# A change to a kernel

A Trainium2 kernel in raw Bass. Each change is traced through the code before it is run; then its result is given, and at the end why.

## The inputs

From the reference program:

~~~python
D_MODEL = 1024
BATCH = 1
SEQ = 256
DEPTH = 2
CTX_LEN = 256
GRID_W = 64
N_HEADS = 8
HEAD_DIM = 64
ATT_W = N_HEADS * HEAD_DIM
WIN_ROWS = 8
WIN_COLS = 16
HY_W = 512
HY_ORDER = 2
HY_SHORT = 3
HY_EMB = 33
HY_BANDS = (HY_EMB - 1) // 2
HY_FILT = 64
HY_DECAY_TARGET = 1e-2
HY_FAST_PCT = 0.3
HY_SLOW_PCT = 1.5
HY_MAX_DECAY = math.log(HY_DECAY_TARGET) / HY_FAST_PCT
HY_MIN_DECAY = math.log(HY_DECAY_TARGET) / HY_SLOW_PCT
HY_DECAY_SHIFT = 0.05
PROJ_W = 3 * ATT_W + 3 * HY_W + 2 * D_MODEL
D_FF = 2816
N_EXPERTS = 8
TOP_K = 2
N_DENSE = (DEPTH + 1) // 2
N_MOE = DEPTH // 2
N_MOD = 6
EPS = 1e-6
kernel_name = "hybrid_na_hyena_moe_dit_block"
_drawn_inputs = setup_inputs
def setup_inputs(seed: int = 0) -> dict:
    key = jax.random.key(seed)
    ks = jax.random.split(key, 32)
    f32 = jnp.float32
    def nrm(k, shape, s):
        return s * jax.random.normal(k, shape, f32)
    D = D_MODEL
    return {
        'x': nrm(ks[0], (BATCH, SEQ, D), 1.0),
        'c': nrm(ks[1], (BATCH, D), 1.0),
        'ctx': nrm(ks[2], (BATCH, CTX_LEN, D), 1.0),
        'c_ctx': nrm(ks[3], (D,), 1.0),
        'w_mod': nrm(ks[4], (DEPTH, D, N_MOD * D), 0.5 * D ** -0.5),
        'b_mod': nrm(ks[5], (DEPTH, N_MOD * D), 0.02),
        'norm1_g': 1.0 + nrm(ks[6], (DEPTH, D), 0.02),
        'norm2_g': 1.0 + nrm(ks[7], (DEPTH, D), 0.02),
        'w_in': nrm(ks[8], (DEPTH, D, PROJ_W), D ** -0.5),
        'rpb': nrm(ks[9], (DEPTH, N_HEADS, 2 * WIN_ROWS - 1, 2 * WIN_COLS - 1), 0.1),
        'hy_conv_w': nrm(ks[10], (DEPTH, HY_SHORT, 3 * HY_W), HY_SHORT ** -0.5),
        'hy_conv_b': nrm(ks[11], (DEPTH, 3 * HY_W), 0.02),
        'hy_w1': nrm(ks[12], (DEPTH, HY_EMB, HY_FILT), HY_EMB ** -0.5),
        'hy_b1': nrm(ks[13], (DEPTH, HY_FILT), 0.1),
        'hy_w2': nrm(ks[14], (DEPTH, HY_FILT, HY_FILT), HY_FILT ** -0.5),
        'hy_b2': nrm(ks[15], (DEPTH, HY_FILT), 0.1),
        'hy_w3': nrm(ks[16], (DEPTH, HY_FILT, HY_ORDER * HY_W), 0.05 * HY_FILT ** -0.5),
        'hy_freq': 1.0 + nrm(ks[17], (DEPTH, 2, HY_FILT), 0.02),
        'hy_bias': nrm(ks[18], (DEPTH, HY_ORDER, HY_W), 0.5),
        'w_pa': nrm(ks[19], (DEPTH, ATT_W, D), ATT_W ** -0.5),
        'w_pb': nrm(ks[20], (DEPTH, HY_W, D), HY_W ** -0.5),
        'w_o': nrm(ks[21], (DEPTH, D, D), D ** -0.5),
        'ffn_w1': nrm(ks[22], (N_DENSE, D, D_FF), D ** -0.5),
        'ffn_w3': nrm(ks[23], (N_DENSE, D, D_FF), D ** -0.5),
        'ffn_w2': nrm(ks[24], (N_DENSE, D_FF, D), D_FF ** -0.5),
        'moe_router': nrm(ks[25], (N_MOE, D, N_EXPERTS), D ** -0.5),
        'moe_w1': nrm(ks[26], (N_MOE, N_EXPERTS, D, D_FF), D ** -0.5),
        'moe_w3': nrm(ks[27], (N_MOE, N_EXPERTS, D, D_FF), D ** -0.5),
        'moe_w2': nrm(ks[28], (N_MOE, N_EXPERTS, D_FF, D), D_FF ** -0.5),
        'final_g': 1.0 + nrm(ks[29], (D,), 0.02),
    }
def setup_inputs(seed=0):
    import zlib
    import numpy as np
    out = dict(_drawn_inputs(seed))
    spreads = {}
    factors = {'norm1_g': 6.966,
     'norm2_g': 15.917,
     'rpb': 48.185,
     'hy_conv_b': 8.0,
     'hy_b1': 3.435,
     'hy_b2': 2.899,
     'hy_freq': 8.0,
     'final_g': 8.87}
    for name, (base, spread) in spreads.items():
        noise = np.random.default_rng([zlib.crc32(name.encode()), seed]).standard_normal(out[name].shape)
        drawn = base * np.exp(spread * noise) if base else spread * noise
        out[name] = __import__('jax').numpy.asarray(drawn.astype(out[name].dtype))
    for name, factor in factors.items():
        out[name] = (out[name] * factor).astype(out[name].dtype)
    return out
~~~

## The kernel

This version passes the check below. Parts that the changes do not touch are left out, as marked.

~~~python
import math
from contextlib import ExitStack
import numpy as np
import concourse.bass as bass
from concourse import mybir
F32 = mybir.dt.float32
R32 = mybir.dt.float32r
U32 = mybir.dt.uint32
ALU = mybir.AluOpType
ACT = mybir.ActivationFunctionType
AX = mybir.AxisListType.X
P = 128
D = 1024
DK = D // P
L = 256
TOK = 2 * L
PROJ = 5120
ATT_W, HY_W = 512, 512
OFF_U, OFF_GA, OFF_GB = 1536, 3072, 4096
HEADS, HD = 8, 64
GRID, WIN = 64, 16
RPB_R, RPB_C = 15, 31
FF = 2816
FK = FF // P
NE = 8
BLK = 256
NB = FF // BLK
NFFT = 384
BINS = 128
HALF = 64
EPS = 1e-6
SCALE = HD ** -0.5
NEG = -1e30
MAGIC = 1.5 * 2.0 ** 23
TWO_PI_PARTS = (6.28125, 0.0019350051879882812, 3.0199157663446036e-07)
PI_CLIP = 3.1415925
HTB = (1, 2, 3, 0)
SMALL = (("cc", 2 * DK), ("ident", P), ("b_mod", 96), ("norm1_g", 2 * DK), ("norm2_g", 2 * DK),
         ("final_g", DK), ("hy_conv_w", 72), ("hy_conv_b", 24), ("hy_bias", 16), ("moe_router", DK * 8))
SMALL_AT = {name: sum(c for _, c in SMALL[:i]) for i, (name, _) in enumerate(SMALL)}
N_SMALL = sum(c for _, c in SMALL)
POS_AT, FW1_AT, FW2_AT, FB_AT, N_MLP = 0, 256, 384, 448, 452
MOD_U, U_U, QKV_U, MERGE_U, WO_U, UP_U, DOWN_U = 24, 6, 6, 16, 4, 22, 16
MRING = 4
MCH = 48
# ... lines 46 to 51 stand in the diff
CAP, GRP = 96, 32
ROUNDS = 3
FF_W = (256, 256, 192)
UNIT_KB = 8
SLOTS_KB = (48, 56, 64, 72, 80, 88, 96, 108, 116, 163, 171, 0, 8, 16)
EARLY_SLOTS = 11
RING = len(SLOTS_KB)
GATHERS = ((0, 1), (2, 3, 4), (5, 6, 7))
GATHER_STEPS = (4, 8, 8)
GATHER_AT = {es[0]: i_ for i_, es in enumerate(GATHERS)}
GATHER_OF = {e_: i_ for i_, es in enumerate(GATHERS) for e_ in es}
SEQ = []
for e_ in range(8):
    SEQ += [(e_, "up1", 0), (e_, "up3", 0)] + [(e_ - 1, "down", 2)] * (e_ > 0)
    SEQ += [(e_, "up1", 1), (e_, "up3", 1), (e_, "down", 0), (e_, "up1", 2), (e_, "up3", 2), (e_, "down", 1)]
SEQ.append((7, "down", 2))
def units_of(kind, r):
    return 3 if kind == "down" and r == 2 else 4
FIRST = {s_: sum(units_of(*q_[1:]) for q_ in SEQ[:i_]) for i_, s_ in enumerate(SEQ)}
N_EXPERT_UNITS = sum(units_of(*q_[1:]) for q_ in SEQ)
def unit_bases():
    base, n = [{}, {}], 0
    for l in range(2):
        stages = [("u", U_U), ("qkv", QKV_U), ("merge", MERGE_U), ("wo", WO_U)]
        if l == 0:
            stages += [("up", UP_U), ("down", DOWN_U)]
        for name, count in stages:
            base[l][name] = n
            n += count
    return base, n
def build(nc, t, out):
    base, n_units = unit_bases()
    top = ExitStack()
    with top:
        def sem(name):
            return top.enter_context(nc.semaphore(name))
        def sb(stack, name, shape, dt=F32):
            return stack.enter_context(nc.sbuf_tensor(name, shape, dt))
        X = sb(top, "x_residual", [P, DK, TOK])
        small = sb(top, "small_inputs", [P, N_SMALL])
        def part_of(name, spec=None, **sizes):
            a = SMALL_AT[name]
            ap = small[:, a:a + dict(SMALL)[name]]
            return ap.rearrange(spec, **sizes) if spec else ap
        cvec = part_of("cc", "p (k s) -> p k s", s=2)
        ident = part_of("ident")
        bmod = part_of("b_mod")
        g1 = part_of("norm1_g", "p (l k) -> p l k", l=2)
        g2 = part_of("norm2_g", "p (l k) -> p l k", l=2)
        gf = part_of("final_g")
        cw = part_of("hy_conv_w", "p (l j m) -> p l j m", l=2, j=3)
        cb = part_of("hy_conv_b", "p (l m) -> p l m", l=2)
        hyb = part_of("hy_bias", "p (l o c) -> p l o c", l=2, o=2)
        router = part_of("moe_router", "p (k e) -> p k e", k=DK)
        ones = sb(top, "ones", [P, P])
        eps = sb(top, "eps", [P, 1])
        unused = sb(top, "unused", [P, 1])
        svec = sb(top, "svec", [P, DK, P // MRING])
        mod = sb(top, "modulation", [P, 2 * MCH, 2])
        na1 = sb(top, "norm1_scale", [P, DK, 2])
        na2 = sb(top, "norm2_scale", [P, DK, 2])
        rs = sb(top, "rms", [P, TOK])
        mrow = rs[:, 0:BLK]
        sq = sb(top, "squares", [P, 2, TOK])
        act1 = sb(top, "filter_act", [P, L])
        PS = top.enter_context(nc.psum_tensor("psum", [P, 8, 512], F32))
        st = ExitStack()
        raw = sb(st, "raw_units", [P, 2, 2048])
        WH = sb(st, "units_hi", [P, 2, 2048], R32)
        WL = sb(st, "units_lo", [P, 2, 2048], R32)
        m1 = ExitStack()
        mring = sb(m1, "mod_units", [P, MRING, 2048])
# ... lines 124 to 146 left out
        taps = place("filter_taps", 67, [P, 2, 2, HY_W])
# ... lines 148 to 233 left out
        md_row, md_tr, md_out = sem("md_row"), sem("md_turn"), sem("md_out")
# ... lines 235 to 265 left out
        def mslot(l, i, n):
            if (l, i) == (1, MTRIPS - 1):
# ... lines 268 to 286 left out
        pooled = [0, 6, 6, 6, 0, 0]
        adds_before = [sum(c - 1 for c in pooled[:q] if c) for q in range(6)]
# ... lines 289 to 310 left out
        def mod_rows_out(l, i):
            return PS[:, 6 if (l, i) == (1, MTRIPS - 1) else MODB, 0:BLK]
        def mod_turn_out(l, i):
            return PS[:, 6, BLK:2 * BLK] if (l, i) == (1, MTRIPS - 1) else PS[:, MTB, 0:BLK]
# ... lines 315 to 320 left out
        def _(sp):
# ... lines 322 to 333 left out
            for l in range(2):
# ... lines 335 to 355 left out
                else:
                    with sp.Fori(0, U_U // 2) as i:
                        for s in range(2):
                            free(b["u"] + 2 * i + s)
                            sp.wait_ge(n_pe, 8 * 2 + pooled[2])
# ... lines 361 to 380 left out
                    with sp.Fori(0, NB) as i:
                        for s, w in enumerate(("ffn_w1", "ffn_w3")):
                            free(b["up"] + 2 * i + s)
                            load(0, s, raw[:, s, :], unit(t[w], i))
                    def down_loads(i):
                        for s in range(2):
                            free(b["down"] + 2 * i + s)
                            load(0, s, raw[:, s, 0:11 * P], unit(t["ffn_w2"], 2 * i + s))
                    with sp.Fori(0, DK) as i:
                        down_loads(i)
            sp.wait_ge(unit_done, base[1]["wo"])
            sp.wait_ge(m_lo, 8)
            for n in range(MRING):
                sp.dma_start(mslot(1, MTRIPS - 1, n), t["w_mod"][1][MOD_U - MRING + n]).then_inc(m2_in[n], 16)
            def experts(g):
                for e, kind, r in SEQ:
                    for u in range(units_of(kind, r)):
                        n = unit_at(g, e, kind, r) + u
                        if n >= RING:
                            sp.wait_ge(e_use, n - RING + 1)
                        elif n == LATE_MOD_SLOT:
                            sp.wait_ge(md_pe, 2 * MOD_U)
                        elif n == EARLY_SLOTS:
                            sp.wait_ge(lo_done, n_units)
                            sp.wait_ge(unit_done, n_units)
                        if kind == "down":
                            into, src = ering[n % RING][:], t["moe_w2"][e, 4 * r + u]
                        elif r < 2:
                            into, src = ering[n % RING][:], t["moe_" + kind][e, 4 * r + u]
                        else:
                            into, src = ering[n % RING][:, 0:8 * FF_W[2]], t["moe_" + kind + "_rest"][e, u]
                        sp.dma_start(into, src).then_inc(e_in[n % RING], 16)
            experts(0)
            sp.wait_ge(flag_ready, 1)
            with sp.If(sp.value_load(overi[0:1, 0:1], min_val=0, max_val=1) == 1):
                experts(1)
                experts(2)
            for i in range(4):
                sp.wait_ge(o_ready, 2 * i + 2)
                sp.dma_start(out[2 * i * P:(2 * i + 2) * P].rearrange("(k p) t -> p k t", p=P),
                             X[:, 2 * i:2 * i + 2, L:TOK]).then_inc(out_done, 16)
            sp.wait_ge(out_done, 64)
        @block.gpsimd
        def _(pool):
            def load(dst, src, s):
                pool.dma_start(dst, src).then_inc(s, 16)
            load(small[:], t["small"], consts_in)
            def dft_loads():
                load(dftf[:], t["dftf"], dft_in)
                load(dfti[:], t["dfti"], dft_in)
            def square_add(q, k):
                c0 = norm_c0[q]
                pool.wait_ge(n_sq, 8 * q + k + 1)
                if k == 1 and q > 1:
                    pool.wait_ge(n_pe, 8 * q)
                if k > 1:
                    pool.wait_ge(n_add, adds_before[q] + k - 1)
                one = sq[:, 0, c0:TOK] if k == 1 else square_sum(q)
                nc.gpsimd.tensor_tensor(square_sum(q), one, sq[:, k % 2, c0:TOK], ALU.add).then_inc(n_add, 1)
            def mod1_loads(i):
                for n in range(MRING):
                    pool.wait_ge(md_pe, MOD_U + MRING * i + n - MRING + 1)
                    load(mring[:, n, :], t["w_mod"][1][MRING * i + n], m1_in[n])
            for l in range(2):
                if l == 1:
                    load(decays[1][:], t["decay"], tap_in[1])
                    load(dftks[1][:], t["dftk"], tap_in[1])
                    pool.wait_ge(unit_done, base[0]["down"])
                    mod1_loads(0)
                    for k in range(1, MTRIPS - 1):
# ... lines 451 to 460 stand in the diff
                pool.wait_ge(y_lo, (2 if l == 0 else 3))
                load(mask[:], t["mask"], bias_in)
                load(bias[:], t["rpb"][l], bias_in)
                for k in range(1, pooled[2 * l + 1]):
                    square_add(2 * l + 1, k)
            pool.wait_ge(unit_done, base[1]["wo"])
            load(tri[:], t["tri"], bias_in)
            load(iot[:], t["iota"], bias_in)
        @block.scalar
        def _(act):
            A = nc.scalar.activation
            def hi(u, s, half, n=2048):
                act.wait_ge(raw_in[s], 16 * half + 16)
                if not isinstance(u, int) or u >= 2:
                    act.wait_ge(unit_done, u - 1)
                A(WH[:, s, 0:n], raw[:, s, 0:n], ACT.Copy).then_inc(hi_done, 1)
            def gate_hi(u, i, j):
                act.wait_ge(raw_in[0], 16 * (u // 2) + 16)
                if j == 0:
                    act.wait_ge(half_done, i)
                else:
                    act.wait_ge(unit_done, u - 1)
                to, of = (w.rearrange("p (k j f) -> p k j f", j=2, f=P)[:, :, j, :] for w in (WH[:, 0, :], raw[:, 0, :]))
                A(to, of, ACT.Copy).then_inc(hi_done if j else half_hi, 1)
            def ahead_loop(b, i, stride, n):
                u0 = b + n + 2
                hi(u0 + stride * i, n % 2, u0 // 2 + (stride // 2) * i)
            def norm_square(q, k):
                c0 = norm_c0[q]
                if q >= 4:
                    if k >= 4:
                        act.wait_ge(n_pe, 8 * q + k - 3)
                    A(last_square(k), X[:, k, L:TOK], ACT.Square).then_inc(n_sq, 1)
                    return
                if 2 <= k < pooled[q] + 2:
                    act.wait_ge(n_add, adds_before[q] + max(1, k - 2))
                elif 8 * q + k >= 2:
                    act.wait_ge(n_pe, 8 * q + k - 1)
                slot = k % 2
                A(sq[:, slot, c0:TOK], X[:, k, c0:TOK], ACT.Square).then_inc(n_sq, 1)
            def root_table():
                A(unused[:], eps[:, 0:1], ACT.Sqrt)
            def norm_root(q):
                c0 = norm_c0[q]
                act.wait_ge(n_pe, 8 * q + 8)
                A(rs[:, c0:TOK], PS[:, 0 if q >= 4 else 7, c0:TOK], ACT.Sqrt, bias=eps[:, 0:1], scale=1.0 / D).then_inc(n_rt, 1)
            def norm_hi(q, shift, hh, first=0, count=2 * DK):
                mb = MCH * (q // 2) + shift * DK
                todo = norm_items(q)
                for j in range(first, min(first + count, len(todo))):
                    k, s = todo[j]
                    it = items_before[q] + j
                    act.wait_ge(n_t, it + 1)
                    dst = hh[:, k, 0:L] if q == 3 else hh[:, k, s * L:(s + 1) * L]
                    A(dst, sq[:, it % 2, 0:L], ACT.Identity,
                      bias=mod[:, mb + k, s:s + 1]).then_inc(n_hi, 1)
            def spectrum_out(l, q):
                act.wait_ge(f_pe, 7 * l + 4 + q)
                o, g = q // 3, q % 3
                bins = PS[:, spectrum_bank(l, q), :]
                if g == 0:
                    A(spec[:, o, 0, :], bins, ACT.Copy)
                    A(spec[:, o, 2, :], bins, ACT.Copy).then_inc(f_ac, 1)
                elif g == 1:
                    A(spec[:, o, 1, :], bins, ACT.Identity, scale=dftks[l][:, 0, 6 * HALF:6 * HALF + 1])
                    act.wait_ge(f_ac, 6 * l + 4 + q)
                    A(spec[0:1, o, 2, :], bins[0:1, :], ACT.Copy).then_inc(f_ac, 1)
                else:
                    A(spec[0:HALF, o, 3, :], bins[0:HALF, :], ACT.Copy)
                    A(spec[HALF:BINS, o, 3, :], bins[0:HALF, :], ACT.Copy)
# ... lines 531 to 790 left out
        def _(dve):
# ... lines 792 to 815 left out
            def mod_row(l, i):
                dve.wait_ge(md_pe, MOD_U * l + MRING * i + MRING)
                V_.tensor_copy(mod_rows(l, i), mod_rows_out(l, i)).then_inc(md_row, 1)
            def mod_out(l, i):
                dve.wait_ge(md_tr, MTRIPS * l + i + 1)
                m = bass.ds(MCH * l + 2 * MRING * i, 2 * MRING)
                turned = mod_turn_out(l, i).rearrange("p (j n x) -> p n j x", j=2, n=MRING)[:, :, :, 0:2]
                TT(mod[:, m, :].rearrange("p (n j) s -> p n j s", j=2), turned,
                   bmod[:, m].rearrange("p (n j) -> p n j", j=2).unsqueeze(3).to_broadcast([P, MRING, 2, 2]),
                   ALU.add).then_inc(md_out, 1)
            def mod_both(l, i):
                mod_row(l, i)
                mod_out(l, i)
# ... lines 829 to 860 left out
            for l in range(2):
# ... lines 862 to 875 left out
                if l == 0:
# ... lines 877 to 883 left out
                    mod_row(0, 1)
                    lo(0, 0)
                    mod_out(0, 1)
                    dve.wait_ge(md_out, 2)
# ... lines 888 to 896 left out
                for n in range(U_U):
# ... lines 898 to 911 left out
                    if l == 0 and n < LATE_TRIP - 2:
                        mod_row(0, 2 + n)
                    if l == 0 and 1 <= n < LATE_TRIP - 1:
                        mod_out(0, 1 + n)
                if l == 0:
                    dve.wait_ge(md_out, LATE_TRIP)
# ... lines 918 to 995 left out
                        V_.tensor_reduce(nmax[:, n % 32:n % 32 + 1], S[:, n % 2, 0:width], AX, ALU.max,
                                         negate=True).then_inc(a_sc, 1)
                    if m >= 2 and m - 2 < len(steps) and steps[m - 2][1] == HEADS - 1:
                        n = att_n + m - 2
                        dve.wait_ge(a_ex, n + 1)
                        r0 = (n + 1 - HEADS) % 32
                        link(V_.reciprocal(rsum[:, r0:r0 + HEADS], psums[:, r0:r0 + HEADS]))
                        V_.tensor_copy(rs[:].rearrange("p (h d) -> p h d", h=HEADS),
                                       rsum[:, r0:r0 + HEADS].unsqueeze(2).to_broadcast([P, HEADS, HD])).then_inc(a_rb, 1)
                    if m >= 3 and m - 3 < len(steps) and steps[m - 3][1] == HEADS - 1:
                        dve.wait_ge(a_o, (att_n + m - 2) // 2)
                        link(V_.tensor_copy(ON[:], PS[:, 7, :]))
                        dve.wait_ge(a_ot, att_q + 1)
                        TT(ON[:], ON[:], PS[:, 6, :], ALU.mult).then_inc(a_on, 1)
                    if m >= 4 and steps[m - 4][1] == HEADS - 1:
                        qc = steps[m - 4][0]
                        dve.wait_ge(a_hi, att_q + 1)
                        TT(OAL[:, :, qc * P:(qc + 1) * P], ON[:].rearrange("p (c q) -> p c q", c=4),
                           OAH[:, :, qc * P:(qc + 1) * P].bitcast(F32), ALU.subtract).then_inc(a_lo, 1)
                        att_q += 1
                    i, r = divmod(m, per_pair)
                    if r == 0 and 1 <= i <= 4:
                        dve.wait_ge(g_sig, 4 * l + i)
                        dve.wait_ge(unit_done, b["merge"] + 2 * i)
                        STT(part[:, 2 * i - 2:2 * i, c0:TOK], sq[:, :, c0:TOK], 1.0, PS[:, 2:4, c0:TOK], ALU.add, ALU.mult).then_inc(g_part, 1)
                        merge_lo(2 * i + 1)
                    if r == half_at and i < 4:
                        gate_lo(b["merge"] + 2 * i + 2, 7 * l + i + 1, 0)
                    if r == low_at and i < 4:
                        gate_lo(b["merge"] + 2 * i + 2, 7 * l + i + 1, 1)
                att_n += len(steps)
                for i in range(4):
                    u = b["merge"] + 8 + 2 * i
                    sg, bank = sgs[i % 2], 4 * (i % 2)
                    if i < 3:
                        gate_lo(u + 2, 7 * l + 5 + i, 0)
                        gate_lo(u + 2, 7 * l + 5 + i, 1)
                    else:
                        merge_lo(16)
                    dve.wait_ge(m_sig, 4 * l + i + 1)
                    dve.wait_ge(unit_done, u + 2)
                    link(STT(sg[:, :, c0:TOK], sg[:, :, c0:TOK], 1.0, PS[:, bank + 2:bank + 4, c0:TOK], ALU.add, ALU.mult))
                    TT(sg[:, :, c0:TOK], sg[:, :, c0:TOK], part[:, 2 * i:2 * i + 2, c0:TOK], ALU.add).then_inc(m_sum, 1)
                    merge_lo(8 + 2 * i + 3)
                    dve.wait_ge(m_hi, 4 * l + i + 1)
                    STT(ML[:, 2 * i:2 * i + 2, c0:TOK], sg[:, :, c0:TOK], 0.5, MH[:, 2 * i:2 * i + 2, c0:TOK].bitcast(F32),
                        ALU.mult, ALU.subtract).then_inc(m_lo, 1)
                for n in range(WO_U):
                    dve.wait_ge(unit_done, b["wo"] + n + 1)
                    for j in range(2):
                        for s in range(l, 2):
                            m = 2 * n + j
                            cols = slice(s * L, (s + 1) * L)
                            last = STT(X[:, m, cols], PS[:, 2 * (n % 2) + j, cols], mod[:, MCH * l + GATE1 * DK + m, s:s + 1],
                                       X[:, m, cols], ALU.mult, ALU.add)
                    last.then_inc(evac, 1)
                    if l == 0 or n < 2:
                        lo(b["wo"] + n + 2, n % 2)
                norm_reciprocal(2 * l + 1)
                if l == 0:
                    norm_lo(1, SHIFT2, na2, HH, HL)
                    for credit in (up_mid, up_lo):
                        dve.nop().then_inc(credit, 1)
                    mod_both(0, LATE_TRIP)
                    with dve.Fori(0, NB) as i:
                        lo(b["up"] + 2 * i + 2, 0)
                        lo(b["up"] + 2 * i + 3, 1)
                        dve.wait_ge(up_silu, i + 2)
                        dve.wait_ge(unit_done, b["up"] + 2 * i + 2)
                        TT(sq[:, :, :], sq[:, :, :], PS[:, 2:4, :], ALU.mult).then_inc(up_mid, 1)
                        dve.wait_ge(up_hi, i + 1)
# ... lines 1067 to 1078 stand in the diff
                        for s in range(2):
                            cols = slice(s * L, (s + 1) * L)
                            last = STT(X[:, m, cols], PS[:, m % 2, cols], mod[:, GATE2 * DK + m, s:s + 1],
# ... lines 1082 to 1087 stand in the diff
                    mod_row(1, MTRIPS - 1)
            def tokens_lo(hf):
                for c in range(2):
                    dve.wait_ge(h_ev, 2 * hf + c + 1)
                    TT(HTL[:, c, hf * 512:(hf + 1) * 512], PS[:, HTB[2 * hf + c], :],
                       HTH[:, c, hf * 512:(hf + 1) * 512].bitcast(F32), ALU.subtract).then_inc(h_lo, 1)
            def each_expert(ap, shape):
                return ap.unsqueeze(3).to_broadcast(shape)
            dve.wait_ge(bias_in, 16 * 6)
            dve.wait_ge(r_pe, 1)
            link(V_.tensor_copy(logits[:], PS[:, 4:6, 0:NE]))
            for c in range(2):
                last = V_.max(tv[:, c, :], logits[:, c, :])
            link(last)
            for c in range(2):
                last = V_.max_index(ti[:, c, :], tv[:, c, :], logits[:, c, :])
            link(last)
            link(V_.tensor_copy(tif[:], ti[:]))
            four = [P, 2, 2, NE]
            link(TT(oh[:, :, 0:2, :], iot[:, 0:NE].unsqueeze(1).unsqueeze(1).to_broadcast(four),
                    each_expert(tif[:, :, 0:2], four), ALU.is_equal))
            TT(msk[:], oh[:, :, 0, :], oh[:, :, 1, :], ALU.add).then_inc(r_mask, 1)
            TT(gt[:, :, 0:1], tv[:, :, 1:2], tv[:, :, 0:1], ALU.subtract).then_inc(r_top, 1)
            dve.wait_ge(r_mask, 1)
            link(TS(rank[:], msk[:], -1000.0, 1000.0, ALU.mult, ALU.add))
            tokens_lo(0)
            mod_out(1, MTRIPS - 1)
            dve.wait_ge(r_rank, 1)
            link(TT(rank[:], rank[:], PS[:, 5, 0:2 * NE].rearrange("p (c e) -> p c e", c=2), ALU.add))
            def gate_weights():
                dve.wait_ge(r_ev, 1)
                link(TS(gt[:, :, 2:3], gt[:, :, 1:2], 1.0, None, ALU.add))
                link(V_.reciprocal(gt[:, :, 2:3], gt[:, :, 2:3]))
                link(TT(gt[:, :, 3:4], gt[:, :, 1:2], gt[:, :, 2:3], ALU.mult))
                link(TT(oh[:, :, 2:4, :], oh[:, :, 0:2, :], each_expert(gt[:, :, 2:4], four), ALU.mult))
                link(TT(wex[:], oh[:, :, 2, :], oh[:, :, 3, :], ALU.add))
            def overflow():
                dve.wait_ge(r_cnt, 1)
                link(V_.tensor_reduce(over[:, 0:1], PS[:, 4, 0:NE], AX, ALU.max))
                TS(overi[:, 0:1], over[:, 0:1], CAP + 0.5, None, ALU.is_gt).then_inc(flag_ready, 1)
                dve.wait_ge(flag_ready, 1)
            def experts(g):
                def gathered(i):
                    for j in range(1, GATHER_STEPS[i], 2):
                        dve.wait_ge(g_pe, gather_steps_before(g, i) + j + 1)
                        V_.tensor_copy(*gather_out(i, j)).then_inc(g_dve, 1)
                def product(e, r):
                    n = ROUNDS * (NE * g + e) + r
                    dve.wait_ge(e_silu, n + 1)
                    dve.wait_ge(e_use, done_at(g, e, "up3", r))
                    if n:
                        dve.wait_ge(e_tr, 2 * n)
                    w = FF_W[r]
                    TT(mid[:, :, 0:w], sil[:, :, 0:w], up_out(2, w), ALU.mult).then_inc(e_mid, 1)
                def turned(e, r):
                    n = ROUNDS * (NE * g + e) + r
                    dve.wait_ge(e_tr, 2 * n + 2)
                    if r:
                        dve.wait_ge(e_use, done_at(g, e, "down", r - 1))
                    elif e:
                        dve.wait_ge(e_use, done_at(g, e - 1, "down", 2))
                    if r == 2:
                        V_.tensor_copy(midT[:, 4:6, :], PS[:, 7, 0:2 * CAP].rearrange("p (t j) -> p t j", t=2)).then_inc(e_t1, 1)
                    else:
                        of = PS[:, 7, 0:ROUNDS * P].rearrange("p (r j) -> p r j", r=ROUNDS)
                        V_.tensor_copy(midT[:, 4:7, :], of[:, :, 0:CAP])
                        V_.tensor_copy(midT[:, 7, :].rearrange("p (r j) -> p r j", r=ROUNDS), of[:, :, CAP:P]).then_inc(e_t1, 1)
                def weighted(e):
                    dve.wait_ge(e_use, done_at(g, e, "down", 2))
                    if e:
# ... lines 1158 to 1235 left out
        def _(pe):
# ... lines 1237 to 1253 left out
            def norm_sums(q, ks=range(DK)):
                c0 = norm_c0[q]
                for k in ks:
                    if k < pooled[q] - 1:
                        continue
                    if k == pooled[q] - 1:
                        pe.wait_ge(n_add, adds_before[q] + pooled[q] - 1)
                        MM(PS[:, 7, c0:TOK], ones[:], square_sum(q), start=True, stop=False).then_inc(n_pe, pooled[q])
# ... lines 1262 to 1264 left out
            def mod_units(l, i):
                if l or i:
                    pe.wait_ge(md_row, MTRIPS * l + i)
                rows = P // MRING
                for k in range(DK):
                    for n in range(MRING):
                        if k == 0 and (l, i) == (1, MTRIPS - 1):
                            pe.wait_ge(m2_in[n], 16)
                        elif k == 0 and l:
                            pe.wait_ge(m1_in[n], 16 * (i + 1))
                        elif k == 0 and i:
                            pe.wait_ge(m0_in[n], 16 * i)
                        elif k == 0:
                            pe.wait_ge(m_in[n], 16)
                        last = MM(mod_rows_out(l, i)[n * rows:(n + 1) * rows], svec[:, k, :],
                                  mslot(l, i, n)[:, k * BLK:(k + 1) * BLK], start=k == 0, stop=k == DK - 1)
                        if k == DK - 1:
                            last.then_inc(md_pe, 1)
            def mod_turn(l, i):
                pe.wait_ge(md_row, MTRIPS * l + i + 1)
                if l or i:
                    pe.wait_ge(md_out, MTRIPS * l + i)
                for j in range(2):
                    last = TR(mod_turn_out(l, i)[:, j * P:(j + 1) * P], mod_rows(l, i)[:, j * P:(j + 1) * P], ident)
                last.then_inc(md_tr, 1)
# ... lines 1290 to 1297 left out
            def hyena_inputs(l):
                for n in range(U_U):
# ... lines 1300 to 1306 left out
                    if l == 0 and 1 <= n < LATE_TRIP - 1:
                        mod_turn(0, 1 + n)
                    if l == 0 and n < LATE_TRIP - 2:
                        mod_units(0, 2 + n)
                    if n == 0:
                        pe.wait_ge(f_ac, 4 + 6 * l + 4 - 2 * l)
            def filter_taps(l):
                pe.wait_ge(tap_in[l], 16 * 3)
                r = slice(64 * l, 64 * l + 64)
                for o in range(2):
                    for pc in range(2):
                        last = MM(PS[:, 2 * l + 2 * o + pc, :], act1[r, pc * P:(pc + 1) * P], fw3s[l][r, o, :],
                                  start=True, stop=True)
                last.then_inc(f_pe, 1)
# ... lines 1321 to 1350 left out
            filter_taps(0)
# ... lines 1352 to 1354 left out
            mod_units(0, 0)
            filter_spectra(0, 2, 3)
            mod_turn(0, 0)
            filter_spectra(0, 3, 5)
            mod_units(0, 1)
            filter_spectra(0, 5)
            mod_turn(0, 1)
            conv_items = 0
            att_n = att_q = 0
            for l in range(2):
                b = base[l]
                c0 = 0 if l == 0 else L
                pe.wait_ge(md_out, MTRIPS * 2 - 1 if l else 2)
# ... lines 1368 to 1376 left out
                pe.wait_ge(md_out, MTRIPS * 2 - 1 if l else LATE_TRIP)
# ... lines 1378 to 1530 left out
                    if m >= 3 and steps[m - 3][1] == HEADS - 1:
                        sums_turn(min(m, len(steps)))
                        att_q += 1
                att_n += len(steps)
                pe.wait_ge(a_lo, att_q)
                for i in range(4):
                    u, bank = b["merge"] + 8 + 2 * i, 4 * (i % 2)
                    if i:
                        pe.wait_ge(half_lo, 7 * l + 4 + i)
                        if i >= 2:
                            pe.wait_ge(m_sig, 4 * l + i - 1)
                        for j in range(2):
                            if j:
                                ready(u)
                            for k in range(DK):
                                last = mm3(PS[:, bank + j, c0:TOK], WH[:, 0, cols(0, k, j)], WL[:, 0, cols(0, k, j)],
                                           HH[:, k, c0:TOK], HL[:, k, c0:TOK], k == 0, k == DK - 1)
                            if j == 0 and i < 3:
                                last.then_inc(half_done, 1)
                        last.then_inc(unit_done, 1)
                    ready(u + 1)
                    if i == 0:
                        pe.wait_ge(g_part, 4 * l + 4)
                    if i >= 2:
                        pe.wait_ge(m_sum, 4 * l + i - 1)
                    features(1, bank + 2, c0, OAH, OAL, range(4)).then_inc(unit_done, 1)
                for n in range(WO_U):
                    ready(b["wo"] + n)
                    pe.wait_ge(evac, evb[l]["wo"] + n - 1)
                    if n == 0:
                        for k in range(DK):
                            if k % 2 == 0:
                                pe.wait_ge(m_lo, 4 * l + 1 + k // 2)
                            for j in range(2):
                                last = mm3(PS[:, j, c0:TOK], WH[:, 0, cols(0, k, j)], WL[:, 0, cols(0, k, j)],
                                           MH[:, k, c0:TOK], ML[:, k, c0:TOK], k == 0, k == DK - 1)
                    else:
                        last = features(n % 2, 2 * (n % 2), c0, MH, ML)
                    last.then_inc(unit_done, 1)
                    if n:
                        norm_sums(2 * l + 1, (2 * n - 2, 2 * n - 1))
                norm_sums(2 * l + 1, (DK - 2, DK - 1))
                if l == 0:
                    mod_units(0, LATE_TRIP)
                    ready(b["up"])
                    pe.wait_ge(evac, evb[0]["wo"] + WO_U)
                    streamed(1, 0).then_inc(unit_done, 1)
                    def up_second(i):
                        ready(b["up"] + 2 * i + 1)
                        pe.wait_ge(up_mid, i + 1)
                        features(1, 2, 0, HH, HL).then_inc(unit_done, 1)
                    up_second(0)
                    mod_turn(0, LATE_TRIP)
                    with pe.Fori(1, NB) as i:
                        ready(b["up"] + 2 * i)
                        pe.wait_ge(up_silu, i + 1)
                        features(0, 0, 0, HH, HL).then_inc(unit_done, 1)
                        up_second(i)
                    pe.wait_ge(up_silu, NB + 1)
                    for m in range(DK):
                        pe.wait_ge(evac, evb[l]["down"] + m - 1)
                        for s in range(2):
                            ready(b["down"] + 2 * m + s)
                            for n in range(11):
                                w = slice(n * P, (n + 1) * P)
                                k = 11 * s + n
                                if m == 0 and k % 2 == 0:
                                    pe.wait_ge(up_lo, k // 2 + 2)
                                last = mm3(PS[:, m % 2, :], WH[:, s, w], WL[:, s, w], MDH[:, k, :], MDL[:, k, :],
                                           k == 0, k == FK - 1)
# ... lines 1601 to 1613 stand in the diff
                pe.wait_ge(n_hi, items_before[3] + k + 1)
                for c in range(2):
                    last = MM(PS[:, 4 + c, 0:NE], mo_h[:, k, c * P:(c + 1) * P], router[:, k, :], start=k == 0, stop=k == DK - 1)
                if k == DK - 1:
                    last.then_inc(r_pe, 1)
                for c in range(2):
                    turned = TR(PS[:, HTB[2 * (k // 4) + c], k % 4 * P:(k % 4 + 1) * P], mo_h[:, k, c * P:(c + 1) * P], ident)
                    if k % 4 == 3:
                        turned.then_inc(h_tr, 1)
            mod_turn(1, MTRIPS - 1)
            pe.wait_ge(r_mask, 1)
            MM(PS[:, 5, 0:2 * NE], tri[:], msk[:].rearrange("p c e -> p (c e)"), start=True, stop=True)
            MM(PS[:, 5, NE:2 * NE], ones[:], msk[:, 0, :], start=False, stop=True, skip_group_check=True).then_inc(r_rank, 1)
            MM(PS[:, 4, 0:NE], ones[:], msk[:, 0, :], start=True, stop=False)
            MM(PS[:, 4, 0:NE], ones[:], msk[:, 1, :], start=False, stop=True).then_inc(r_cnt, 1)
            pe.wait_ge(h_ev, 2)
            pe.wait_ge(h_lo, 2)
            def experts(g):
                def gather(i):
                    first, n = GATHERS[i][0], len(GATHERS[i])
                    kp, before = DK // GATHER_STEPS[i], gather_steps_before(g, i)
                    for j in range(GATHER_STEPS[i]):
                        if i == 0 and g == 0 and j == 2:
                            pe.wait_ge(h_ev, 4)
                            pe.wait_ge(h_lo, 4)
                        if j >= 2:
                            pe.wait_ge((g_act, g_dve)[j % 2], (before + j) // 2)
                        elif i:
                            pe.wait_ge((e_t0, e_t1)[j % 2], ROUNDS * (NE * g + first - 1) + 2)
                        for kk in range(kp):
                            k = kp * j + kk
                            for h, src in enumerate((HTH, HTL)):
                                for c in range(2):
                                    ins = MM(PS[:, 6 + j % 2, kk * n * CAP:(kk + 1) * n * CAP], src[:, c, k * P:(k + 1) * P],
                                             sel[:, c, first:first + n, :], start=h + c == 0, stop=h + c == 2)
                        ins.then_inc(g_pe, 1)
                def arrived(n):
                    pe.wait_ge(e_in[n % RING], 16 * (n // RING + 1))
                def up(e, kind, r):
                    n, m = unit_at(g, e, kind, r), ROUNDS * (NE * g + e) + r
                    w, bank = FF_W[r], (0, 2)[kind == "up3"]
                    if m:
                        pe.wait_ge(e_mid if kind == "up3" else e_silu, m)
                    if kind == "up1" and r == 0 and e in GATHER_AT:
                        pe.wait_ge(g_act, gather_steps_before(g, GATHER_AT[e] + 1) // 2)
                        pe.wait_ge(g_dve, gather_steps_before(g, GATHER_AT[e] + 1) // 2)
                    at = e - GATHERS[GATHER_OF[e]][0]
                    for u in range(4):
                        arrived(n + u)
                        W = ering[(n + u) % RING][:, 0:8 * w].rearrange("p (k c f) -> p k c f", k=2, c=4)
                        for kk in range(2):
                            k = 2 * u + kk
                            for rr in range(ROUNDS):
                                o = part_out(bank, rr, w)
                                for q in range(4):
                                    s, c = (q, rr) if q < 3 else (rr, 3)
                                    ins = MM(o[GRP * q:GRP * (q + 1), :], G[:, k, at, GRP * s:GRP * (s + 1)], W[:, kk, c, :],
                                             start=k == 0 and rr % 2 == 0, stop=k == DK - 1, skip_group_check=True)
                        ins.then_inc(e_use, 1)
                def turn(e, r):
                    n = ROUNDS * (NE * g + e) + r
                    pe.wait_ge(e_mid, n + 1)
                    for h in range(2):
                        if r == 0 and e == 0:
                            pe.wait_ge(p_w, g + 1)
                        elif r == 1 and e:
                            pe.wait_ge(sc_ev, 4 * (NE * g + e - 1) + 3 + h)
                        else:
                            pe.wait_ge((e_t0, e_t1)[h], n)
                            if r == 2 and e + 1 in GATHER_AT:
# ... lines 1684 to 1772 left out
                if g == 0:
                    pe.wait_ge(md_out, 2 * MTRIPS)
# ... lines 1775 to 1922 left out
~~~

## The check

Each version is built for the chip and then run in the instruction-level simulator with its race detector on. The run must end, and the outputs must be finite and agree with the reference within bounds. A version can fail by a data race, a semaphore race, a deadlock, NaN or inf, wrong values, a read of memory that it has not written, or a refusal by the build. The simulator fills memory that was never written with NaN and refuses most reads of bytes that still belong to an earlier tile.

## Change 1, to the kernel above

~~~diff
--- before.py
+++ after.py
@@ -46,6 +46,7 @@
 MTRIPS = MOD_U // MRING
 MODB, MTB = 4, 5
 LATE_MOD_SLOT = 7
+DOWN_TRIPS = {2: 0, 5: 1, 7: 2, 10: 3, 12: 4}
 LATE_TRIP = MTRIPS - 1
 QK_AT = [{0: (0,), 1: (1,), 2: (2,), 3: (3,)}, {0: (0, 1), 1: (2, 3)}]
 SHIFT1, SCALE1, GATE1, SHIFT2, SCALE2, GATE2 = range(6)
@@ -451,10 +452,10 @@
                         mod1_loads(k)
                         if k > 1:
                             square_add(2, k - 1)
+                    for k in range(MTRIPS - 2, pooled[2]):
+                        square_add(2, k)
                     pool.wait_ge(md_pe, 2 * MOD_U - MRING)
                     load(fw3s[1], t["hy_w3"], tap_in[1])
-                    for k in range(MTRIPS - 2, pooled[2]):
-                        square_add(2, k)
                 pool.wait_ge(unit_done, base[l]["u"] + 1 - l)
                 dft_loads()
                 pool.wait_ge(y_z, (4 if l == 0 else 6))
@@ -1067,12 +1068,14 @@
                         TT(MDL[:, bass.ds(2 * i, 2), :], sq[:, :, :], MDH[:, bass.ds(2 * i, 2), :].bitcast(F32),
                            ALU.subtract).then_inc(up_lo, 1)
                     dve.wait_ge(md_out, MTRIPS)
+                    def down_trip(h):
+                        if h in DOWN_TRIPS:
+                            mod_row(1, DOWN_TRIPS[h])
+                        if h - 1 in DOWN_TRIPS:
+                            mod_out(1, DOWN_TRIPS[h - 1])
                     for m in range(DK):
-                        if 1 <= m < MTRIPS:
-                            mod_row(1, m - 1)
                         lo(b["down"] + 2 * m + 2, 0, 11 * P if m < DK - 1 else 2048)
-                        if 1 <= m < MTRIPS:
-                            mod_out(1, m - 1)
+                        down_trip(2 * m)
                         if m == DK - 1:
                             decayed(1)
                         dve.wait_ge(unit_done, b["down"] + 2 * m + 2)
@@ -1082,6 +1085,7 @@
                                        X[:, m, cols], ALU.mult, ALU.add)
                         last.then_inc(evac, 1)
                         lo(b["down"] + 2 * m + 3, 1, 11 * P if m < DK - 1 else 2048)
+                        down_trip(2 * m + 1)
                     dve.wait_ge(md_out, 2 * MTRIPS - 1)
                 else:
                     norm_lo(3, SHIFT2, na2, None, None)
@@ -1601,13 +1605,13 @@
                             last.then_inc(unit_done, 1)
                             if s == 0 and m:
                                 norm_sums(2, [m - 1])
-                            if s == 0 and 1 <= m < MTRIPS:
-                                mod_turn(1, m - 1)
-                        if m < MTRIPS - 1:
-                            mod_units(1, m)
-                        if m == DK - 2:
-                            pe.wait_ge(md_out, 2 * MTRIPS - 1)
-                            filter_taps(1)
+                            if 2 * m + s - 1 in DOWN_TRIPS:
+                                mod_turn(1, DOWN_TRIPS[2 * m + s - 1])
+                            if 2 * m + s in DOWN_TRIPS:
+                                mod_units(1, DOWN_TRIPS[2 * m + s])
+                            if s == 0 and m == DK - 1:
+                                pe.wait_ge(md_out, 2 * MTRIPS - 1)
+                                filter_taps(1)
             mod_units(1, MTRIPS - 1)
             pe.wait_ge(n_rt, 4)
             for k in range(DK):
~~~

### Trace

1. The hunks, in the diff's order.
 - Constants: `DOWN_TRIPS = {2: 0, 5: 1, 7: 2, 10: 3, 12: 4}` maps a half-trip number h = 2m+s to a layer-1 modulation trip.
 - Pool: `square_add(2, k)` for k = 4, 5 moves ahead of the `md_pe` wait and the `fw3s[1]` load. Semaphores `n_sq`, `n_add`, `md_pe`, `tap_in[1]`.
 - DVE, first: `mod_row(1, m-1)` and `mod_out(1, m-1)` become `down_trip(2*m)` after the first `lo`. Banks 4 and 5, `md_row`, `md_out`.
 - DVE, second: `down_trip(2*m + 1)` after the second `lo`.
 - PE: `mod_turn` and `mod_units` are keyed by h, and `filter_taps(1)` moves from the end of m = 6 to m = 7, s = 0. Banks 2 to 5, `f_pe`.

2. Constants. `MTRIPS = MOD_U // MRING` = 24/4 = 6, so layer 1 must run trips 0 to 4 here, trip 5 remaining at `mod_units(1, MTRIPS - 1)`. The table has exactly trips 0 to 4 in ascending order. No two keys are adjacent, so at no h does `down_trip` call both `mod_row` and `mod_out`. All keys plus one are at most 13, inside h = 0..15.

3. PE schedule by hand: units 0 at h=2, turn 0 at 3; units 1 at 5, turn 1 at 6; units 2 at 7, turn 2 at 8; units 3 at 10, turn 3 at 11; units 4 at 12, turn 4 at 13. DVE does row i at the units' h and out i at the turn's h. Counts: `mod_units(1, i)` waits `md_row >= 6 + i`, meaning row i-1 has left bank 4. `mod_turn(1, i)` waits `md_row >= 7 + i` and `md_out >= 6 + i`. Trip 0 needs `md_row` 6, which `mod_both(0, LATE_TRIP)` supplies. All are met in order.

4. Could DVE and PE block each other on the first trip? DVE at m=1 has done `lo` of down unit 4, then `mod_row(1,0)` waits `md_pe` 28. PE at h=2 needs unit 2's lo part, made by DVE at m=0, and then issues `mod_units(1,0)`. At h=3 PE needs unit 3's lo part, made at the end of m=0; it increments `unit_done` before `mod_turn(1,0)`. DVE's `unit_done` wait therefore passes, it evacuates, makes lo of unit 5, and `down_trip(3)` waits `md_tr`, issued already. No cycle.

5. Middle trip, odd key: h=5 is reached by DVE after the evacuation of m=2 and lo of unit 7, so `mod_row(1,1)` waits only on PE's `mod_units(1,1)`, which follows unit 5's `unit_done`. At h=6 PE's evac condition asks for m=1's evacuation, already given, and `mod_turn(1,1)` needs `md_row` 8, which arrives. DVE's lo of unit 8 needs unit 6, whose `unit_done` precedes that turn. Last trip: row 4 at h=12, turn at 13, out after lo of unit 15. The `md_row`/`md_out` chain holds.

6. Is the row buffer overwritten before the transpose reads it? `mod_row(1, i)` follows `mod_out(1, i-1)` on DVE, and the latter waited `md_tr`. If the rows lie in `mrow = rs[:, 0:BLK]` (`mod_rows` is left out), the next other writer is `norm_root(2)`, which waits `n_pe >= 24`; the k=7 sum comes after turn 4 on PE. The Trainium skill's TensorE page says MATMULs start and complete in program order, so that count covers turn 4's read.

7. Pool reorder: does it create or avoid a cycle? `norm_sums(2, [5])` at m=6, s=0 (h=12) waits `n_add >= 5 + 5`, the k=5 add, and stands before `mod_units(1,4)` in the new order. Had the `md_pe >= 44` wait stayed ahead of adds 4 and 5, PE would wait on itself, since 44 is reached by trip 4. With adds first, Pool needs only `mod1_loads(4)`, whose last wait is `md_pe >= 24+16+3-3` = 40, reached by trip 3 at h=10. The cycle is absent.

8. Do the later trips starve the squares? `mod1_loads(2)` completes its waits after trip 1 (h=5), `mod1_loads(3)` after trip 2 (h=7), `mod1_loads(4)` after trip 3 (h=10). ACT's `norm_square(2, k)` needs adds max(1, k-2): k=2 needs add 1, behind `mod1_loads(2)`, available after h=5. X[:, 2] itself is evacuated only after unit 5, and trip 1 needs no further ACT work. k=4 needs add 2, after h=7, while X[:, 4] needs unit 9. k=5 needs add 3, after h=10, while X[:, 5] needs unit 11. k=6 and 7 need adds 4 and 5, which follow directly. The ACT call sites are left out, but the data they read already postdates each gate.

9. Do loads wait on squares in a loop? `mod1_loads(3)` sits behind add 1, `n_sq >= 18`, needing m=1's evacuation; it feeds trip 3 at h=10. `mod1_loads(4)` sits behind add 2, m=2's evacuation; it feeds h=12. Both sources are much earlier. The square slots stay protected: `norm_square` k waits add k-2, the last reader of its slot k%2.

10. `fw3s[1]`: its load still waits `md_pe >= 44`, so trip 4 has finished with the mring units it may overlay. `filter_taps(1)` waits `tap_in[1] >= 48`, the full total of three DMAs, decay, dftk and hy_w3. The load needs h=12's units and add 5, both before h=14. Moving it after two adds cannot hang.

11. `filter_taps(1)` at h=14 writes banks 2, 3, 4, 5. It first waits `md_out >= 11`: six from layer 0 plus trips 0 to 4, the last issued by DVE at h=13. That orders the VectorE reads of bank 4 (rows) and bank 5 (turned) before it. Banks 2 and 3 were last read by the up stage, closed through the `up_lo` waits at m=0. The down products sit in banks 0 and 1, norm sums in 7. No bank conflict.

12. Does DVE's `decayed(1)` at m=7 block PE before the taps? DVE reaches it after lo of unit 16, which needs unit 14 done; that increment precedes `norm_sums(2,[6])` and the taps. Next layer's raw loads wait `n_pe >= 22`, produced at h=12. The taps now follow `norm_sums(2,[6])`, which needs m=6's square: evacuation 6 is done by DVE before `decayed(1)`, and add 4 by Pool. Unit 15's lo part was made at the end of m=6, so PE continues, and the `f_pe` order is unchanged, taps first for layer 1.

13. Weighing. Every wait count is reached and every buffer reuse is ordered. The riskiest new access is the taps' write to banks 4 and 5 soon after trip 4, closed by `pe.wait_ge(md_out, 2 * MTRIPS - 1)`; the riskiest wait is the k=5 add before `mod_units(1,4)`, closed by the Pool reorder. The left-out ACT order is the remaining doubt. The forecast is a pass.

Verdict before the run: it passes the check (chance of passing: 88 in 100).

### Result

The version passed the check.

## Why change 1 passed

A near version deadlocked:

~~~text
DeadlockException: Deadlock detected!
simulate(): machine quiescent with 12 timeline(s) still parked — deadlock:
  Core 0: PE waits for PL, PL waits for PE.
  The program has branches, so an instruction said to be still to come may never run.
  Core 0: PE is stuck at I-9491 (EventSemaphore, just before kernel.py:1265): n_add (Sem144) is 8 and must be >= 10. PL I-2106 (TensorTensor, kernel.py:440) would add 1, but comes 2 instructions after I-2103, where PL is stuck; 6 more instructions would add to it.
[cut]
~~~

From that version to this one:

~~~diff
--- before.py
+++ after.py
@@ -453,8 +453,8 @@
                         if k > 1:
                             square_add(2, k - 1)
+                    for k in range(MTRIPS - 2, pooled[2]):
+                        square_add(2, k)
                     pool.wait_ge(md_pe, 2 * MOD_U - MRING)
                     load(fw3s[1], t["hy_w3"], tap_in[1])
-                    for k in range(MTRIPS - 2, pooled[2]):
-                        square_add(2, k)
                 pool.wait_ge(unit_done, base[l]["u"] + 1 - l)
                 dft_loads()
~~~

It could most easily have broken at h = 12 on PE. There `norm_sums(2, [m - 1])` runs with k = 5 and waits `n_add >= adds_before[2] + pooled[2] - 1` = 5 + 5 = 10, and it stands before `mod_units(1,4)`. The modulation count is then 24 + 16 = 40, and only trip 4 takes it to 44, the value of `pool.wait_ge(md_pe, 2 * MOD_U - MRING)`.

In this version `for k in range(MTRIPS - 2, pooled[2])` adds squares 4 and 5 ahead of that wait. They need no trip beyond 3, so `n_add` reaches 10, PE goes on to trip 4, and the `fw3s[1]` load follows.

The near version keeps the wait first. Its message has PE at `n_add` 8, needing 10. Eight is five from q = 1 plus adds 1 to 3, so Pool had stopped before add 4, at the `md_pe` wait: the message has PL waiting for PE, and between adds 3 and 4 that is Pool's only wait on a count that PE raises. Six further adds after I-2106 fit add 5 and the five of q = 3.

The kernel before the change had the wait first too, but ran trip 4 at m = 4, before the k = 5 sum at m = 6. The deciding rule is in the code: each queue issues in order, so a wait must not stand ahead of an increment that its own satisfaction needs.

The trace in hindsight. The forecast was right. Step 7 decided it, with the near version's cycle worked out in full.

Three statements are too broad. Step 7: "Pool needs only `mod1_loads(4)`"; the adds also wait on squares, add 5 on `n_sq >= 22`, which step 8 covers. Step 9: "`norm_square` k waits add k-2"; k = 2 waits add 1, by `max(1, k - 2)`, and k = 0 and 1 wait on `n_pe`. Slot reuse stays safe. Step 8: "the data they read already postdates each gate" fails at k = 2, since unit 5's `unit_done` precedes trip 1 on PE, so X[:, 2] can be ready before add 1; trip 1 needs no ACT work, so nothing hangs.

Step 6 leans on unprinted `mod_rows`, step 8 on unprinted ACT call sites, and step 5 on unprinted `evb`. The pass settles those doubts for the simulator; the chip was not run.

To carry over. When producer trips are moved later on one engine, find every other queue's wait on their count and check that nothing behind that wait feeds a wait ahead of the moved trips.
